# A change to a kernel

A Trainium2 kernel in raw Bass. Each change is traced through the code before it is run; then its result is given, and at the end why.

## The inputs

From the reference program:

~~~python
D_MODEL = 2048
BATCH = 1
SEQ = 256
DEPTH = 1
DEC_BATCH = 8
DEC_SEQ = 8
PAST_LEN = 256
PAGE_SIZE = 128
F32 = jnp.float32
N_META = 16
RMS_EPS = 1e-6
M_H = 4
M_DK = 128
M_DV = 256
M_CHUNK = 64
F_BIAS_INIT = 3.0
A_H = 8
A_DH = 128
IDX_H = 16
IDX_D = 64
TOPK_MAX = 256
Q_BLOCK = 128
REL_BUCKETS = 32
REL_MAX_DIST = 128
PEER_H = 8
PEER_DQ = 256
N_KEYS = 128
N_EXPERTS = N_KEYS * N_KEYS
PEER_TOPK = 16
PEER_BLOCK = 128
IN_SPLITS = (M_H * M_DK, M_H * M_DK, M_H * M_DV, M_H * M_DV, M_H, M_H,
             A_H * A_DH, A_H * A_DH, A_H * A_DH, IDX_H * IDX_D, IDX_D, IDX_H)
P_IN = sum(IN_SPLITS)
MIX = M_H * M_DV + A_H * A_DH
kernel_name = 'mlstm_dsa_peer_hybrid_step'
_drawn_inputs = setup_inputs
def setup_inputs(seed: int = 0) -> dict:
    key = jax.random.key(seed)
    ks = jax.random.split(key, 24)
    n_pages = PAST_LEN // PAGE_SIZE
    n_used = DEC_BATCH * n_pages
    n_pool = n_used + max(1, n_used // 4)
    def nrm(k, shape, s):
        return jax.random.normal(k, shape, F32) * s
    page_table = jax.random.permutation(ks[8], n_pool)[:n_used].reshape(DEC_BATCH, n_pages).astype(jnp.int32)
    return {
        'x_prompt': nrm(ks[0], (BATCH, SEQ, D_MODEL), 1.0),
        'x_sample': nrm(ks[1], (DEC_BATCH, DEC_SEQ, D_MODEL), 1.0),
        'cache_k': nrm(ks[2], (DEPTH, n_pool, PAGE_SIZE, A_H, A_DH), 1.0),
        'cache_v': nrm(ks[3], (DEPTH, n_pool, PAGE_SIZE, A_H, A_DH), 1.0),
        'cache_kidx': nrm(ks[4], (DEPTH, n_pool, PAGE_SIZE, IDX_D), 1.0),
        'state_C': nrm(ks[5], (DEPTH, DEC_BATCH, M_H, M_DK, M_DV), 0.1),
        'state_n': nrm(ks[6], (DEPTH, DEC_BATCH, M_H, M_DK), 0.1),
        'state_m': nrm(ks[7], (DEPTH, DEC_BATCH, M_H), 1.0),
        'page_table': page_table,
        'meta_tokens': nrm(ks[9], (N_META, D_MODEL), 1.0),
        'rel_bias': nrm(ks[10], (REL_BUCKETS, A_H), 0.5),
        'final_norm_g': 1.0 + nrm(ks[11], (D_MODEL,), 0.02),
        'norm1_g': 1.0 + nrm(ks[12], (DEPTH, D_MODEL), 0.02),
        'w_in': nrm(ks[13], (DEPTH, D_MODEL, P_IN), D_MODEL ** -0.5),
        'b_i': nrm(ks[14], (DEPTH, M_H), 0.1),
        'b_f': F_BIAS_INIT + nrm(ks[15], (DEPTH, M_H), 0.1),
        'mh_norm_g': 1.0 + nrm(ks[16], (DEPTH, M_H * M_DV), 0.02),
        'w_out': nrm(ks[17], (DEPTH, MIX, D_MODEL), MIX ** -0.5),
        'norm2_g': 1.0 + nrm(ks[18], (DEPTH, D_MODEL), 0.02),
        'peer_wq': nrm(ks[19], (DEPTH, D_MODEL, PEER_H * PEER_DQ), D_MODEL ** -0.5),
        'peer_k1': nrm(ks[20], (DEPTH, PEER_H, N_KEYS, PEER_DQ // 2), (PEER_DQ // 2) ** -0.5),
        'peer_k2': nrm(ks[21], (DEPTH, PEER_H, N_KEYS, PEER_DQ // 2), (PEER_DQ // 2) ** -0.5),
        'peer_u': nrm(ks[22], (DEPTH, N_EXPERTS, D_MODEL), D_MODEL ** -0.5),
        'peer_v': nrm(ks[23], (DEPTH, N_EXPERTS, D_MODEL), PEER_H ** -0.5),
    }
def setup_inputs(seed=0):
    import zlib
    import numpy as np
    out = dict(_drawn_inputs(seed))
    spreads = {}
    factors = {'final_norm_g': 8.423, 'b_f': 8.0, 'mh_norm_g': 3.107, 'norm2_g': 3.274}
    for name, (base, spread) in spreads.items():
        noise = np.random.default_rng([zlib.crc32(name.encode()), seed]).standard_normal(out[name].shape)
        drawn = base * np.exp(spread * noise) if base else spread * noise
        out[name] = __import__('jax').numpy.asarray(drawn.astype(out[name].dtype))
    for name, factor in factors.items():
        out[name] = (out[name] * factor).astype(out[name].dtype)
    return out
~~~

## The kernel

This version passes the check below. Parts that the changes do not touch are left out, as marked.

~~~python
from contextlib import ExitStack
import numpy as np
import concourse.bass as bass
from concourse import mybir
ALU = mybir.AluOpType
ACT = mybir.ActivationFunctionType
F32 = mybir.dt.float32
I32 = mybir.dt.int32
U32 = mybir.dt.uint32
FR = mybir.dt.float32r
AX_X = mybir.AxisListType.X
P = 128
D = 2048
KC = D // P
META, SEQ, SB, ST = 16, 256, 8, 8
TP = META + SEQ
TS = SB * ST
T = TP + TS
N = SEQ + TS
MH, DK, DV = 4, 128, 256
# ... lines 21 to 30 left out
PH, PK = 8, 16
# ... lines 32 to 53 left out
NG, ND, NW, NF, NH = 4, 4, 6, 7, 4
NQ = 3
HELD = (KC - 2, KC - 1)
RING = KC - len(HELD)
# ... lines 58 to 67 left out
SM = 100
IROWS = MH + IH
def bucket_of(rel):
# ... lines 71 to 73 left out
    scale = np.float32(np.log(128 / half))
    large = half + (np.log(nf / np.float32(half)).astype(np.float32) / scale * np.float32(BUCKETS - half)).astype(np.int32)
# ... lines 76 to 103 left out
    at, packed, col = {}, [], 0
    for name, a in out.items():
        at[name] = (col, a.shape)
# ... lines 107 to 109 left out
def plan_jobs():
# ... lines 111 to 113 left out
    early = [(key, n % 8) for n, key in enumerate(jobs)] + [(("gcols",), 4), (("bias", 0), 5), (("bias", 1), 6)] + [(("bt", h), 4 + h % 4) for h in range(AH)]
# ... lines 115 to 133 left out
    jobs = early + [(key, n % 8) for n, key in enumerate(jobs)]
    lane = 0
    for q in range(SB + 2):
        for key, at_ in (("sL", q), ("sP", q - 1)):
            if 0 <= at_ < SB:
                jobs.append(((key, at_), lane % 6))
# ... lines 140 to 151 left out
    for n, (key, b) in enumerate(jobs):
# ... lines 153 to 155 left out
def build(nc, a, o, consts, const_at):
    JOB, HOME, TURN = plan_jobs()
    ctx = ExitStack()
    base = 16512
    def at(name, offset, shape, dt=F32):
        return nc.alloc_sbuf_tensor_at(name, shape, dt, offset=base + offset, align_bytes=4)
    def sem(name):
        return ctx.enter_context(nc.semaphore(name))
    UV_DR = a["peer_uv"]
    ROUNDS = [PH * PK, PH * PK, PH * PK // 2]
    FIRST = [0, PH * PK, 2 * PH * PK]
    TOTAL = sum(ROUNDS)
    COLS = [P, P, TS]
    def tile_of(r):
        t = 0 if r < FIRST[1] else 1 if r < FIRST[2] else 2
        return t, r - FIRST[t]
    APART = tuple(range(3, PH * PK - 4, 4))
    def sums_by(r):
        return r + 1 - sum(1 for n in APART if n <= r)
    def row_used(eng, r):
        if r in APART:
            eng.wait_ge(S["apart_done"], APART.index(r) + 1)
        else:
            eng.wait_ge(S["acc_done"], sums_by(r))
# ... lines 180 to 182 left out
        part, k = n // KC, n % KC
# ... lines 184 to 191 left out
    def tail_sync(sp, out):
        def full_rows(w, part, rows_=range(KC)):
# ... lines 194 to 198 left out
        def weight_rows(w, part):
            for f, k in ((f, k) for f in range(2) for k in range(KC)):
# ... lines 201 to 203 left out
                last = r - NW - 2 * RING
                if r < NW:
                    full_read(sp, 2 * KC - 1)
                elif last < 0:
                    sp.wait_ge(S["wk_used"], 2 * (KC - 1) + r - NW + 1)
                elif last % KC == KC - 1:
                    take(sp, ("wq", 2, 2 * (last // KC) + 1))
                else:
                    sp.wait_ge(S["wk_used"], 2 * (KC - 1) + 2 * RING + last - last // KC + 1)
                sp.dma_start(wk[r % NW][:], w[P * k:P * k + P, HD * f:HD * f + HD]).then_inc(wk_in[r % NW], 16)
        def broadcast(dst, src, done):
            sp.dma_start(dst[:], bass.AP(tensor=src.tensor, offset=src.offset, ap=[[0, P], [1, D]])).then_inc(S[done], 16)
# ... lines 216 to 218 left out
        full_rows(a["w_out"][0], 0, range(1, 3))
        take(sp, ("sL", SB - 1))
        full_rows(a["w_out"][0], 0, range(3, 6))
        xp, xs = a["x_prompt"][0], a["x_sample"].rearrange("b t d -> (b t) d")
        yp, ys = o["y_prompt"][0], o["y_sample"].rearrange("b t d -> (b t) d")
        take(sp, ("sP", SB - 1))
        full_rows(a["w_out"][0], 0, range(6, KC // 2))
        evacuated(sp, ("sT2",))
        sp.dma_start(h1[0][:], xp[0:P]).then_inc(S["xr_in"], 16)
        full_rows(a["w_out"][0], 0, range(KC // 2, KC))
        broadcast(g2, a["norm2_g"][0], "g2_in")
        full_rows(a["peer_wq"][0], 1, range(KC // 2))
        sp.dma_start(kT12[:], a["keys"].rearrange("d (n k) -> d n k", n=2 * PH)).then_inc(S["keys_in"], 16)
        full_rows(a["peer_wq"][0], 1, range(KC // 2, KC))
        take(sp, ("wq", 0, 3))
        sp.dma_start(h1[1][:], xp[P:2 * P]).then_inc(S["xr_in"], 16)
        for n in range(2):
            sp.dma_start(h1[2][TS * n:TS * n + TS, :], xs).then_inc(S["xr_in"], 16)
        weight_rows(a["w_out"][0], 2)
        weight_rows(a["peer_wq"][0], 3)
        broadcast(gf, a["final_norm_g"], "gf_in")
# ... lines 240 to 249 stand in the diff
            w = COLS[t]
            if r in APART:
                return
            if j == 0:
                if t == 0:
                    banks_idle(pe, ("pS", 0, 3), range(4, 8))
                elif t == 1:
                    banks_idle(pe, ("pS", 2, 3), range(4))
                elif t == 2:
                    pe.wait_ge(S["y_done"], 1)
            if t and j == 0:
                for d in range(4):
                    pe.matmul(accs[t][d][0:w, :], ident[:, 0:w], h1[t][:, 512 * d:512 * d + 512], start=True, stop=False, skip_group_check=True)
# ... lines 263 to 268 stand in the diff
                    pe.matmul(accs[t][d][0:w, :], ident[:, 0:w], h1[t][:, 512 * d:512 * d + 512], start=False, stop=False, skip_group_check=True)
# ... lines 270 to 276 stand in the diff
            for c in range(AH // 2):
                mm = flip(b[:, c * P:(c + 1) * P], outS[:, c * DH:(c + 1) * DH], P)
            close(mm)
        def query(t, q, what):
            b = open_bank((what, t, q))
            evacuated(pe, (("wq" if what == "qt" else "qt"), t, q))
            for n in range(4):
                part = slice((4 * q + n) * P, (4 * q + n + 1) * P)
                if what == "qt":
                    mm = flip(b[:, n * P:(n + 1) * P], qqn[t][:, part], P)
                else:
                    mm = pe.matmul(b[:, n * P:(n + 1) * P], x2T[t][:, 4 * q + n, :], kT12[:, 4 * q + n, :], start=True, stop=True)
            close(mm)
        def first_query(k):
            if k == KC - 4:
                query(0, 0, "qt")
            elif k == KC - 3:
                pe.wait_ge(S["keys_in"], 16)
                query(0, 0, "pS")
            elif k == KC - 2:
                query(0, 1, "qt")
        def product(part, lhs, beside):
            key = ("wo", "wq")[part % 2]
            if part < 2:
# ... lines 301 to 303 left out
                def cell(k, d):
                    n = KC * part + k
                    pe.wait_ge(S["wk_lo"], n + 1)
                    cols = slice(512 * d, 512 * d + 512)
# ... lines 308 to 352 left out
        def project(g, beside):
# ... lines 354 to 359 left out
            for t in tiles:
                for q in range(4):
                    b = open_bank(("xt", t, q))
                    pe.wait_ge(S["x2n_done"], 4 * t + q + 1)
                    for n in range(4):
                        mm = flip(b[:, n * P:(n + 1) * P], x2n[t][:, (4 * q + n) * P:(4 * q + n + 1) * P], P)
# ... lines 366 to 382 left out
        point, done = [0], [0]
        def beside():
            point[0] += 1
            while done[0] < rounds_by(point[0]) - 1:
                add_rows(done[0])
                done[0] += 1
        project(1, beside)
        while done[0] < TOTAL:
            add_rows(done[0])
            done[0] += 1
    def weight_high(act, n):
        act.wait_ge(wf_in[n % NF], 16 * (n // NF + 1))
        if n >= NH:
            full_read(act, n - NH)
        nc.scalar.copy(wfh[n % NH][:], raw_row(n)[:]).then_inc(S["wk_hi"], 1)
    def weight_low(dve, n):
        dve.wait_ge(S["wk_hi"], n + 1)
        nc.vector.tensor_tensor(wfl[n % NF][:], raw_row(n)[:], wfh[n % NH][:].bitcast(F32), ALU.subtract).then_inc(S["wk_lo"], 1)
    def tail_scalar(act, link):
        def exp_gate(t, h):
            act.wait_ge(S["best_done"], PH * t + h + 1)
# ... lines 404 to 411 stand in the diff
            w = COLS[t]
            act.wait_ge(S["sums_ms"], t + 1)
            nc.scalar.activation(ssq[0:w, 0:1], ssq[0:w, 0:1], ACT.Sqrt).then_inc(S["sums_rms"], 1)
        def one_gelu(r):
            t, j = tile_of(r)
            act.wait_ge(S["dot_done"], r + 1)
            dot = dots[t % 2][:, j:j + 1]
            weight = gate[t][:].rearrange("p h k -> p (h k)") if t < 2 else gate2[:]
            nc.scalar.activation(dot, dot, ACT.Gelu).then_inc(S["gelu_done"], 1)
            if t < 2:
                act.wait_ge(S["gate_done"], PH * t + j // PK + 1)
            else:
                act.wait_ge(S["c_rows"], 1)
            act.wait_ge(S["gelu_done"], r + 1)
            nc.scalar.activation(dot, dot, ACT.Copy, scale=weight[:, j:j + 1]).then_inc(S["weight_done"], 1)
            if r not in APART:
                n = sums_by(r) - 1
                if n >= ND:
                    act.wait_ge(S["acc_done"], n - ND + 1)
                act.wait_ge(S["weight_done"], r + 1)
                src = ident if t < 2 else ident2[:]
                nc.scalar.activation(diag[n % ND][:, 0:COLS[t]], src, ACT.Copy, scale=dot).then_inc(S["diag_done"], 1)
            if t and j == 0:
# ... lines 435 to 440 left out
        def project(g, beside):
            tiles = ((0,), (1, 2))[g]
            def squares_of(t, d):
                evacuated(act, ("wo", t, d))
                part = slice(512 * d, 512 * d + 512)
                return nc.scalar.activation(x2n[t][:, part], h1[t][:, part], ACT.Square, accum_out=nst[t][:, d:d + 1])
# ... lines 447 to 492 left out
            else:
                for f in range(2):
                    for _ in range(KC):
                        beside()
                    if f == 0:
                        act.wait_ge(S["e_done"], PH)
# ... lines 499 to 501 left out
            beside()
            for t in tiles:
                for q, what in ((0, "qt"), (1, "qt"), (0, "pS"), (2, "qt"), (1, "pS"), (3, "qt"), (2, "pS"), (3, "pS")):
                    evacuate((what, t, q), (x2T if what == "qt" else sc)[t][:, 4 * q:4 * q + 4, :])
                    if what == "pS":
                        beside()
        project(0, lambda: None)
        exp_gate(0, 0)
        point, done = [0], [0]
        gate_at = {HSTEPS * h - 1: (0, h) for h in range(1, PH)}
        for t in (1, 2):
            gate_at.update({POINTS_B + HSTEPS * (PH * (t - 1) + h) + 5: (t, h) for h in range(PH)})
        def beside():
            point[0] += 1
            while done[0] < min(rounds_by(point[0]), TOTAL):
                one_gelu(done[0])
                done[0] += 1
            if point[0] in gate_at:
                exp_gate(*gate_at[point[0]])
        project(1, beside)
        while done[0] < TOTAL:
            beside()
# ... lines 524 to 529 stand in the diff
            if t == 2:
                pool.wait_ge(S["c_rows"], 1)
            ids = expert2 if t == 2 else expert[t]
            for j in range(ROUNDS[t]):
                r = FIRST[t] + j
                if t < 2 and j % PK == 0:
# ... lines 536 to 543 stand in the diff
        def top_pair(tops, places, src):
            link(nc.vector.max(tops[:, 0:8], src))
            link(nc.vector.max_index(places[:, 0:8], tops[:, 0:8], src))
        def next_pair(tops, places, src):
            link(nc.vector.match_replace(src, tops[:, 0:8], src, GONE))
            link(nc.vector.max(tops[:, 8:16], src))
            link(nc.vector.max_index(places[:, 8:16], tops[:, 8:16], src))
        def key_of(n):
            link(nc.vector.tensor_tensor(equal[:], rows3(placef[:, n, :]), cols3(iota[:, 0:PK]), ALU.is_equal))
            link(nc.vector.tensor_tensor(equal[:], equal[:], cols3(bestf[:, n, :]), ALU.mult))
            link(nc.vector.tensor_reduce(slot[:, n, :], equal[:], AX_X, ALU.add))
        def head_step(t, h, u):
            if u < 2:
                if h % 2 == 0 and u == 0:
                    evacuated(dve, ("pS", t, h // 2))
                top_pair(best[:, u, :], besti[:, u, :], sc[t][:, 2 * h + u, :])
                next_pair(best[:, u, :], besti[:, u, :], sc[t][:, 2 * h + u, :])
            elif u == 2:
                link(nc.vector.tensor_tensor(cand[:].rearrange("p (k j) -> p k j", k=PK), rows3(best[:, 0, :]), cols3(best[:, 1, :]), ALU.add))
                link(nc.vector.tensor_copy(bestf[:], besti[:]))
                top_pair(sums, pair, cand[:])
            elif u == 3:
                next_pair(sums, pair, cand[:])
                nc.vector.tensor_tensor(gate[t][:, h, :], sums[:], sums[:, 0:1].to_broadcast([P, PK]), ALU.subtract).then_inc(S["best_done"], 1)
                link(nc.vector.tensor_scalar(place[:, 0, :], pair[:], 4, None, ALU.logical_shift_right))
                link(nc.vector.tensor_scalar(place[:, 1, :], pair[:], 15, None, ALU.bitwise_and))
                link(nc.vector.tensor_copy(placef[:], place[:]))
            elif u == 4:
                key_of(0)
            else:
                key_of(1)
                nc.vector.scalar_tensor_tensor(expert[t][:, PK * h:PK * h + PK], slot[:, 0, :], float(NK), slot[:, 1, :], ALU.mult, ALU.add).then_inc(S["e_done"], 1)
                dve.wait_ge(S["gate_exp"], PH * t + h + 1)
                link(nc.vector.reciprocal(gsum[t][:, h:h + 1], gsum[t][:, h:h + 1]))
                nc.vector.tensor_scalar(gate[t][:, h, :], gate[t][:, h, :], gsum[t][:, h:h + 1], None, ALU.mult).then_inc(S["gate_done"], 1)
        def halves():
            dve.wait_ge(S["e_done"], PH * 3)
            dve.wait_ge(S["gate_done"], PH * 3)
            flat = gate[2][:].rearrange("p h k -> p (h k)")
            for n in range(2):
                half = slice(TS * n, TS * n + TS)
                link(nc.vector.tensor_copy(gate2[half, :], flat[half, half]))
                ins = nc.vector.tensor_copy(expert2[half, :], expert[2][half, half])
            ins.then_inc(S["c_rows"], 1)
        def row_mean(t):
            w = COLS[t]
            dve.wait_ge(S["sums_sq"], t + 1)
            link(nc.vector.tensor_reduce(yst[0:w, 0:1], ssq[0:w, 0:4], AX_X, ALU.add))
            nc.vector.tensor_scalar(ssq[0:w, 0:1], yst[0:w, 0:1], 1.0 / D, EPS, ALU.mult, ALU.add).then_inc(S["sums_ms"], 1)
        def row_out(t):
            w = COLS[t]
            dve.wait_ge(S["sums_rms"], t + 1)
            link(nc.vector.reciprocal(yst[0:w, 1:2], ssq[0:w, 0:1]))
            dve.wait_ge(S["gf_in"], 16)
# ... lines 598 to 605 stand in the diff
            u = rows_in[r % NG][:, 0:D]
            nc.vector.tensor_tensor_reduce(u, u, x2n[t][:], 1.0, 0.0, ALU.mult, ALU.add, dots[t % 2][:, j:j + 1]).then_inc(S["dot_done"], 1)
        def apart(r):
            n = APART.index(r)
            dve.wait_ge(S["weight_done"], r + 1)
            if n:
                dve.wait_ge(S["apart_done"], n)
            nc.vector.scalar_tensor_tensor(h1[0][:], rows_in[r % NG][:, D:2 * D], dots[0][:, r:r + 1], h1[0][:], ALU.mult, ALU.add).then_inc(S["apart_done"], 1)
        def row_work(r):
            t, j = tile_of(r)
            if t and j == 1:
                row_mean(t - 1)
            if t and j == 2:
                row_out(t - 1)
        def project(g, beside):
            tiles = ((0,), (1, 2))[g]
            def add_input(t, d):
                part = slice(512 * d, 512 * d + 512)
                b = take(dve, ("wo", t, d))
                give(nc.vector.tensor_tensor(h1[t][:, part], h1[t][:, part], b[:], ALU.add), ("wo", t, d))
            if g == 0:
                for n in range(2, KC):
# ... lines 628 to 646 left out
            for t in tiles:
                link(nc.vector.tensor_reduce(nst[t][:, 5:6], nst[t][:, 0:4], AX_X, ALU.add))
                ins = nc.vector.tensor_scalar(nst[t][:, 4:5], nst[t][:, 5:6], 1.0 / D, EPS, ALU.mult, ALU.add)
# ... lines 650 to 653 left out
            for t in tiles:
                link(nc.vector.reciprocal(nst[t][:, 5:6], nst[t][:, 4:5]))
                for q in range(4):
                    part = slice(512 * q, 512 * q + 512)
                    nc.vector.scalar_tensor_tensor(x2n[t][:, part], h1[t][:, part], nst[t][:, 5:6], g2[:, part], ALU.mult, ALU.mult).then_inc(S["x2n_done"], 1)
# ... lines 659 to 681 left out
        left = [(0, h, u) for h in range(1, PH) for u in range(HSTEPS)]
        def beside():
            point[0] += 1
            last = min(rounds_by(point[0]), TOTAL)
            step = True
            while done[0] < last or step:
                r, done[0] = done[0], min(done[0] + 1, last)
                if r < last:
                    one_dot(r)
                    if r - 1 in APART:
                        apart(r - 1)
                if done[0] == last:
                    if left:
                        head_step(*left.pop(0))
                    step = False
                if r < last:
                    row_work(r)
        project(1, beside)
        for t in (1, 2):
            left += [(t, h, u) for h in range(PH) for u in range(HSTEPS)]
            while left:
                beside()
            if t == 2:
# ... lines 705 to 712 stand in the diff
        ident, ones, iota = c0[:, 0:P], c0[:, P:2 * P], c0[:, 2 * P:3 * P]
        gcol = at("gcol", 1536, [P, 56])
        rms1 = at("rms1", 5888, [P, 6])
        small = 7232
        PR = 29696
        CH = T * 4
        projT = at("projT", PR, [P, NJ, T])
        xnat = at("xnat", PR, [P, 3, D])
        WR = PR + NJ * CH
        wring = [at(f"wring{s}", WR + s * 16384, [P, KC, LD]) for s in range(2)]
        mixA, mixB = [at(f"mix{n}", WR + 33024 + 8192 * n, [P, KC, P]) for n in range(2)]
        mixC = at("mixC", WR + 33024 + 16384, [P, KC, TS])
        mix = (mixA, mixB, mixC)
        NR = WR + 33024 + KC * CH
        av_nat = at("av_nat", NR + 16704, [P, 4, AH * DH])
        g1 = at("g1", 8192, [P, D])
        squares = at("squares", 16384, [P, D])
        grow = at("grow", 6016, [56, P])
        xnh = at("xnh", NR + 512, [P, KC, T], FR)
        xnl = at("xnl", WR + 33024, [P, KC, T], FR)
        wh = [at(f"wh{s}", NR + 22016 + 8192 * s, [P, KC, P], FR) for s in range(2)]
# ... lines 734 to 767 left out
        bi = at("bi", small, [MH, 1])
        bf = at("bf", small + 4, [MH, 1])
        m0 = at("m0", small + 8, [MH, SB])
        pages = at("pages", small + 40, [1, SB * 2], I32)
        nrow = at("nrow", small + 104, [SB * MH, P])
        relb = at("relb", small + 616, [BUCKETS, AH])
        npr = at("npr", small + 648, [P, MH])
        nsa = at("nsa", small + 664, [P, SB * MH])
# ... lines 776 to 802 left out
        kT = [at(f"kT{s}", o_, [P, AH, KS]) for s, o_ in enumerate((NR, 113408, PR + 14528))]
        pz = at("pz", 96768, [P, 2, AH, 2 * HS - ST])
        vpage = [at(f"vpage{s}", o_, [P, 2, AH * DH]) for s, o_ in enumerate((PR + 6336, NR + 8448, PR + 22976, PR + 14528))]
# ... lines 806 to 817 left out
        h1 = [at(f"h1_{n}", 8192 + 8192 * n, [P, D]) for n in range(3)]
        rows_in = [at(f"rows_in{n}", 32768 + 16384 * n, [P, 2 * D]) for n in range(NG)]
# ... lines 820 to 822 left out
        wf = [at(f"wf{n}", o_, [P, D]) for n, o_ in enumerate(full_at)]
        wfl = [at(f"wfl{n}", o_, [P, D], FR) for n, o_ in enumerate(full_at)]
        wfh = [at(f"wfh{n}", o_, [P, D], FR) for n, o_ in enumerate((29696, 54272, 46080, 37888))]
        held = [at(f"held{n}", o_, [P, D]) for n, o_ in enumerate((WR + 33024, 162560))]
        lh = at("lh", 16640, [P, KC, P], FR)
        ll = at("ll", 176384, [P, KC, P], FR)
        TK = 124928
        sums = at("sums", TK, [P, PK])
        pair = at("pair", TK + 64, [P, PK], U32)
        best = at("best", TK + 128, [P, 2, PK])
        besti = at("besti", TK + 256, [P, 2, PK], U32)
        bestf = at("bestf", TK + 384, [P, 2, PK])
        place = at("place", TK + 512, [P, 2, PK], U32)
        placef = at("placef", TK + 640, [P, 2, PK])
        slot = at("slot", TK + 768, [P, 2, PK])
        cand = at("cand", TK + 896, [P, PK * PK])
        equal = at("equal", TK + 1920, [P, PK, PK])
        gsum = [at(f"gsum{n}", TK + 2944 + 32 * n, [P, PH]) for n in range(3)]
        ssq = at("ssq", TK + 3040, [P, 4])
        yst = at("yst", TK + 3056, [P, 4])
        nst = [at(f"nst{n}", TK + 3072 + 32 * n, [P, 8]) for n in range(3)]
        ident2 = at("ident2", TK + 3168, [P, TS])
        gf = at("gf", WR + 33024, [P, D])
        mix2 = at("mix2", 128512, [P, KC, P])
        x2n = [at(f"x2n{n}", 154368 + 8192 * n, [P, D]) for n in range(3)]
        x2T = [at(f"x2T{n}", o_, [P, KC, P]) for n, o_ in enumerate((178944, WR + 33024 + 8192, 128512))]
        qqn = [at(f"qqn{n}", o_, [P, D]) for n, o_ in enumerate((187136, 178944, 187136))]
        sc = [at(f"sc{n}", o_, [P, 2 * PH, NK]) for n, o_ in enumerate((187136, 178944, 187136))]
        kT12 = at("kT12", 195328, [P, 2 * PH, NK])
        g2 = at("g2", 203520, [P, D])
        expert = [at(f"expert{n}", 2048 + 512 * n, [P, PH * PK], I32) for n in range(3)]
        gate = [at(f"gate{n}", 3584 + 512 * n, [P, PH, PK]) for n in range(3)]
        dots = [at(f"dots{n}", 5120 + 512 * n, [P, PH * PK]) for n in range(2)]
        expert2 = at("expert2", small, [P, PH * PK // 2], I32)
        gate2 = at("gate2", small + 256, [P, PH * PK // 2])
        bank = [ctx.enter_context(nc.psum_tensor(f"bank{i}", [P, 512], F32)) for i in range(8)]
        accs = [bank[4:8], bank[0:4], bank[4:8]]
        rb_dram = nc.dram_tensor("rb_dram", (AH, RW), F32).ap()
        bank_free = [sem(f"bank_free{i}") for i in range(8)]
        mm_ready = sem("mm_ready")
        S = {n: sem(n) for n in (
            "const_in", "ki_sent", "v_sent", "m_sent", "small_in", "x_in0", "x_in1", "x_in2", "g1_in", "mean_done", "rms_done",
            "gate_rows", "bhot_in", "bt_in", "act_step", "vec_step", "square", "square_used",
            "rnorm_sqrt", "rnorm_done", "xn_done", "xnh_done", "xnl_done", "w_hi", "w_lo", "w_in0", "w_in1",
            "proj_mm", "proj_lo", "proj_hi", "gates", "gates_ln", "rows_done", "rows_exp",
            "decay_done", "decay_raw", "exp_step", "den", "var", "mk_copied", "mix_done", "ssq", "rms", "cout_sent", "c_in", "c_sent",
            "head_zero", "kwz_done", "natk_sent0", "natk_sent1", "out_sent", "row_sent", "relu_used", "logit_done",
            "exp_done", "prob_done", "iqz_zero", "iqz_done", "ki_in", "iqz_half", "sO_done", "pz_zero", "knew_done", "wz_done", "keepS_done",
# ... lines 871 to 877 stand in the diff
        wf_in = [sem(f"wf_in{n}") for n in range(NF)]
        def take(eng, key):
            eng.wait_ge(mm_ready, JOB[key] + 1)
            return bank[HOME[key]]
        def give(ins, key):
            return ins.then_inc(bank_free[HOME[key]], 1)
        def evacuated(eng, key):
            eng.wait_ge(bank_free[HOME[key]], TURN[key] + 1)
        def banks_idle(eng, key, which=range(8)):
            for b in which:
                n = sum(1 for k in JOB if HOME[k] == b and JOB[k] <= JOB[key])
                if n > 0:
                    eng.wait_ge(bank_free[b], n)
        def tile_width(n):
            return SM if n == 1 else P
        def tile_tokens(n):
            return META if n >= 2 and SLOTS[n - 2] in NO_META else 0
        def evacuated_by(n):
            return ("proj_lo", 2 * (n // 4) + n % 4) if n % 4 < 2 else ("proj_hi", 2 * (n // 4) + n % 4 - 1)
        scale_k = float(DK) ** -0.5
        scale_a = float(DH) ** -0.5
        scale_i = float(ID) ** -0.5 * float(IH) ** -0.5
# ... lines 900 to 902 left out
        def _(sp):
            def out(dst, src):
                outs_sent[0] += 1
                sp.dma_start(dst, src).then_inc(S["out_sent"], 16)
# ... lines 907 to 921 left out
            sp.dma_start(g1[:], bass.AP(tensor=g.tensor, offset=g.offset, ap=[[0, P], [1, D]])).then_inc(S["g1_in"], 16)
# ... lines 923 to 946 left out
            src = bass.AP(tensor=rb_dram.tensor, offset=rb_dram.offset, ap=[[1, P], [RW, AH], [1, BTW]])
            sp.dma_start(bt_raw[:], src).then_inc(S["bt_in"], 16)
            for h in range(AH):
                src = bass.AP(tensor=rb_dram.tensor, offset=rb_dram.offset + RW * h + 8, ap=[[1, ST], [1, KS]])
# ... lines 951 to 994 left out
            for i, (_, w_) in enumerate(NAT):
                sp.dma_start(rows_out("kidx", i), nki[0:w_, i, :]).then_inc(S["ki_sent"], 16)
            for i, (_, w_) in enumerate(NAT):
# ... lines 998 to 1035 left out
        def _(pe):
# ... lines 1037 to 1065 left out
            def head_rows(h):
# ... lines 1067 to 1078 left out
                for f in range(2):
                    b = open_bank(("nV", h, f))
                    for j, (c, w) in enumerate(NAT):
                        mm = flip(b[0:w, j * P:(j + 1) * P], projT[:, J_MV + 2 * h + f, c:c + w], P)
                    close(mm)
            def head_sums(h):
                b = open_bank(("nK", h))
                for j, (c, w) in enumerate(NAT):
# ... lines 1087 to 1100 left out
                halves_ = [b[TS // 2 * n:TS // 2 * n + TS // 2, 0:DV + 1] for n in range(2)]
                wide = qz[:].rearrange("p b x -> p (b x)")
                for q in range(SB // 2):
                    for n in range(2):
                        at_ = n * SB // 2 * (TS // 2 + ST) + q * TS // 2
                        pe.matmul(halves_[n], wide[:, at_:at_ + TS // 2], C0[:, n * SB // 2 + q, :], start=(q == 0), stop=False, skip_group_check=True)
                for n in range(2):
                    mm = pe.matmul(halves_[n], gatedS[:, TS // 2 * n:TS // 2 * n + TS // 2], mv_nat[0:TS, 3, :], start=False, stop=True, skip_group_check=True)
                close(mm)
            def head_states(h):
                pe.wait_ge(S["kwz_done"], h + 1)
                for n, q in enumerate(SAMPLE_ORDER):
                    g = SAMPLE_BANK[q]
                    rows_ = slice(TS // 2 * (q // 4), TS // 2 * (q // 4) + TS // 2)
# ... lines 1115 to 1138 left out
            for i, (_, w) in enumerate(XTILES):
# ... lines 1140 to 1148 left out
            for n in range(1, TILES):
# ... lines 1150 to 1153 left out
                if n == HEAD_FIRST - 2:
# ... lines 1155 to 1157 left out
                    for j, (c, w) in enumerate(NAT):
                        mm = flip(b[0:w, MH * j:MH * j + MH], crow[:, c:c + w], MH)
                    for j, (c, w) in enumerate(NTILES):
# ... lines 1161 to 1187 left out
            for i, (c, w) in enumerate(NAT):
                mm = flip(b[0:w, ID * i:ID * i + ID], ikT[0:ID, c:c + w], ID)
            close(mm)
            for i, (c, w) in enumerate(NAT):
# ... lines 1192 to 1299 left out
        def _(act):
            steps = [0]
            def link(ins):
                steps[0] += 1
                ins.then_inc(S["act_step"], 1)
                act.wait_ge(S["act_step"], steps[0])
# ... lines 1306 to 1354 left out
            def head_squares(h):
                b = take(act, ("nK", h))
                nc.scalar.mul(mk_nat[:], b[0:TS, 3 * P:4 * P], scale_k).then_inc(S["mk_copied"], 1)
                for i in range(2):
                    b = take(act, ("mN", h, i))
                    nc.scalar.activation(hst[:, i:i + 1], b[:, DV:DV + 1], ACT.Abs).then_inc(S["den"], 1)
                    nc.scalar.activation(hnorm[i][:], b[:, 0:DV], ACT.Square, accum_out=hst[:, 3 + i:4 + i]).then_inc(S["ssq"], 1)
                b = take(act, ("sN", h))
                nc.scalar.activation(hst[0:TS, 2:3], b[0:TS, DV:DV + 1], ACT.Abs).then_inc(S["den"], 1)
                nc.scalar.activation(hnormS[:], b[0:TS, 0:DV], ACT.Square, accum_out=hst[0:TS, 5:6]).then_inc(S["ssq"], 1)
                b = bank[HOME["nK", h]]
                act.wait_ge(S["decay_done"], 2 * h + 2)
                for j in range(3):
                    w = NAT[j][1]
                    ins = nc.scalar.activation(kw[0:w, j, :], b[0:w, j * P:(j + 1) * P], ACT.Copy, scale=dlast[0:w, j:j + 1])
# ... lines 1370 to 1380 left out
            for n in range(1, TILES + 2):
# ... lines 1382 to 1388 left out
                if n == 4:
                    act.wait_ge(S["gates"], 1)
                    link(nc.scalar.activation(tmp[:], tmp[:], ACT.Exp, scale=-1.0))
                    nc.scalar.activation(tmp[:], tmp[:], ACT.Ln, bias=1.0).then_inc(S["gates_ln"], 1)
                elif n == 9:
                    act.wait_ge(S["rows_done"], 1)
                    nc.scalar.activation(erow[:], mrow[:], ACT.Exp, scale=-1.0)
# ... lines 1396 to 1407 left out
            for i, (_, w) in enumerate(NAT):
                ins = nc.scalar.copy(nki[0:w, i, :], b[0:w, ID * i:ID * i + ID])
            give(ins, ("natki",))
            for i, (_, w) in enumerate(NAT):
# ... lines 1412 to 1414 left out
            for i in range(2):
                for h in range(AH + 3):
                    if h < AH:
                        k = i * AH + h
                        act.wait_ge(S["logit_done"], k + 1)
                        nc.scalar.activation(logit[k % 3][:, 0:SEEN[i]], logit[k % 3][:, 0:SEEN[i]], ACT.Exp, bias=st[:, k % 2:k % 2 + 1], scale=-1.0,
# ... lines 1421 to 1460 left out
        def _(pool):
# ... lines 1462 to 1470 left out
            for h in range(MH):
# ... lines 1472 to 1475 left out
                nc.gpsimd.tensor_tensor(kwz[:], keys_, ends, ALU.mult).then_inc(S["kwz_done"], 1)
# ... lines 1477 to 1480 left out
            for n in range(2):
                rows_ = slice(ID * n, ID * n + ID)
# ... lines 1483 to 1506 left out
        def _(dve):
            steps = [0]
            def link(ins):
                steps[0] += 1
                ins.then_inc(S["vec_step"], 1)
                dve.wait_ge(S["vec_step"], steps[0])
            def row_scale(i):
# ... lines 1514 to 1516 left out
                nc.vector.tensor_scalar(r, r, 1.0 / D, EPS, ALU.mult, ALU.add).then_inc(S["mean_done"], 1)
                dve.wait_ge(S["rms_done"], i + 1)
                link(nc.vector.reciprocal(s, r))
                dve.wait_ge(S["g1_in"], 16)
                nc.vector.scalar_tensor_tensor(xnat[0:w, i, :], xnat[0:w, i, :], s, g1[0:w, :], ALU.mult, ALU.mult).then_inc(S["xn_done"], 1)
# ... lines 1522 to 1528 left out
            def low(n):
                w = tile_width(n)
                dve.wait_ge(S["w_hi"], n)
                part = slice(P * (n % 2), P * (n % 2) + w)
# ... lines 1533 to 1538 left out
            def gate_inputs():
# ... lines 1540 to 1544 left out
                link(nc.vector.tensor_scalar(tmp[:], mrow[:], -1.0, None, ALU.mult))
# ... lines 1546 to 1556 left out
            def index_sum(i, h):
# ... lines 1558 to 1560 left out
                if h == 0:
                    ins = nc.vector.tensor_scalar(keep[i][:, 0:w], relu[k % 3][:, 0:w], wcol[:, i, 0:1], None, ALU.mult)
                else:
                    ins = nc.vector.scalar_tensor_tensor(keep[i][:, 0:w], relu[k % 3][:, 0:w], wcol[:, i, h:h + 1], keep[i][:, 0:w], ALU.mult, ALU.add)
                ins.then_inc(S["relu_used"], 1)
                dve.wait_ge(S["relu_used"], k + 1)
            def best_eight(i, n):
# ... lines 1568 to 1573 left out
                if n == TOPK_P // 8 - 1:
                    link(nc.vector.tensor_scalar(scores, scores, -2.0e38, NEG, ALU.is_gt, ALU.mult))
                    link(nc.vector.tensor_tensor(scores, scores, causal, ALU.add))
            mask = const("decay_p")
            def head_decay(h):
# ... lines 1579 to 1587 left out
                give(nc.vector.tensor_tensor(qz[:, :, 0:ST], projT[:, J_MQ + h, TP:T].rearrange("p (b t) -> p b t", t=ST),
                                             b[:, N:N + TS].rearrange("p (b t) -> p b t", t=ST), ALU.mult), ("mR", h))
# ... lines 1590 to 1592 left out
                for j in range(3):
                    w = NAT[j][1]
                    part = gated[0:w, j, SINCE[j]:SEQ]
                    nc.vector.scalar_tensor_tensor(part, b[0:w, SCORE_AT[j]:SCORE_AT[j] + SEQ - SINCE[j]], scale_k, part, ALU.mult, ALU.mult)
                dve.wait_ge(S["decay_done"], 2 * h + 2)
                give(nc.vector.scalar_tensor_tensor(gatedS[:], b[0:TS, SCORE_AT[3]:SCORE_AT[3] + TS], scale_k, decayS[:], ALU.mult, ALU.mult), ("mS", h))
            def head_norm(h):
# ... lines 1600 to 1602 left out
                link(nc.vector.scalar_tensor_tensor(hst[:, 6:9], hst[:, 0:3], EPS, hst[:, 0:3], ALU.mult, ALU.mult))
                dve.wait_ge(S["ssq"], 3 * (h + 1))
                nc.vector.scalar_tensor_tensor(hst[:, 3:6], hst[:, 3:6], 1.0 / DV, hst[:, 6:9], ALU.mult, ALU.add).then_inc(S["var"], 1)
                dve.wait_ge(S["rms"], h + 1)
                link(nc.vector.reciprocal(hst[:, 9:12], hst[:, 3:6]))
                for i in range(2):
                    give(nc.vector.tensor_scalar(hnorm[i][:], b[i][:, 0:DV], hst[:, 9 + i:10 + i], None, ALU.mult), ("mN", h, i))
                give(nc.vector.tensor_scalar(hnormS[:], b[2][0:TS, 0:DV], hst[0:TS, 11:12], None, ALU.mult), ("sN", h))
            def head_states(h):
                for g, pair in enumerate(((0, 1), (4, 5), (2, 3), (6, 7))):
                    b = take(dve, ("sC", h, g))
                    for q in pair:
                        ins = nc.vector.scalar_tensor_tensor(C0[:, q, 0:DV], C0[:, q, 0:DV], abc[:, q:q + 1], b[:, DV * (q % 2):DV * (q % 2) + DV], ALU.mult, ALU.add)
                    give(ins, ("sC", h, g))
            def head_turns(h):
# ... lines 1618 to 1627 left out
                link(nc.vector.tensor_tensor(state_n, n0[:, :, h], abc[:], ALU.mult))
# ... lines 1629 to 1635 left out
            for n in range(1, TILES + 2):
# ... lines 1637 to 1661 left out
                elif 48 <= n < 56:
# ... lines 1663 to 1665 left out
                    link(nc.vector.tensor_scalar(slot_, slot_, gcol[:, n:n + 1], None, ALU.mult))
                elif n == HEAD_FIRST - 1:
# ... lines 1668 to 1670 left out
                    for j, (_, w) in enumerate(NAT):
                        nc.vector.tensor_copy(ccol[0:w, j, :], b[0:w, MH * j:MH * j + MH])
                    for j, (_, w) in enumerate(NTILES):
# ... lines 1674 to 1693 left out
            for c, w in NTILES:
                nc.vector.tensor_tensor(mix[c // P][:, 0:AH, :], projT[:, J_MV:J_MV + AH, META + c:META + c + w],
                                        projT[:, J_MO:J_MO + AH, META + c:META + c + w], ALU.mult).then_inc(S["mix_done"], 1)
            for i, (_, w) in enumerate(NAT):
# ... lines 1698 to 1708 left out
            for i in range(2):
                if i:
                    dve.wait_ge(S["iqz_zero"], 1)
                    b = take(dve, ("wrep",))
                    give(nc.vector.tensor_tensor(n_block(wz), b[:, 0:TS].rearrange("p (b t) -> p b t", t=ST),
                                                 const("same_t").rearrange("p (b t) -> p b t", t=ST), ALU.mult), ("wrep",))
                    evacuated(dve, ("wrep",))
                    dve.sem_inc(S["wz_done"], 1)
                for h in range(AH + 1):
                    if h < AH:
# ... lines 1719 to 1723 left out
                        give(nc.vector.scalar_tensor_tensor(logit[k % 3][:, 0:w], b[:, 0:w], scale_a, bt[:, h, P - P * i:P - P * i + w], ALU.mult, ALU.add), ("aL", i, h))
# ... lines 1725 to 1727 left out
                    if h:
                        k = i * AH + h - 1
                        dve.wait_ge(S["exp_done"], k + 1)
                        link(nc.vector.reciprocal(st[:, 4 + k % 2:5 + k % 2], st[:, 2 + k % 2:3 + k % 2]))
                        nc.vector.tensor_scalar(logit[k % 3][:, 0:SEEN[i]], logit[k % 3][:, 0:SEEN[i]], st[:, 4 + k % 2:5 + k % 2], None, ALU.mult).then_inc(S["prob_done"], 1)
# ... lines 1733 to 1742 left out
            link(nc.vector.tensor_scalar(keepS[:], scoreS[:], -2.0e38, NEG, ALU.is_gt, ALU.mult))
# ... lines 1744 to 1746 left out
            for q in range(SB + 1):
# ... lines 1748 to 1750 left out
                if q < SB:
# ... lines 1752 to 1754 left out
                    give(nc.vector.scalar_tensor_tensor(logitS[q % 2][:], b[:, 0:KS], scale_a, biasS[:], ALU.mult, ALU.add), ("sL", q))
                    evacuated(dve, ("sL", q))
                    nc.vector.tensor_reduce(stS[:, q % 2:q % 2 + 1], logitS[q % 2][:], AX_X, ALU.max, negate=True).then_inc(S["logitS_done"], 1)
                if q:
                    n = q - 1
                    dve.wait_ge(S["expS_done"], q)
                    link(nc.vector.reciprocal(top8S[:, n % 2:n % 2 + 1], stS[:, 2 + n % 2:3 + n % 2]))
                    nc.vector.tensor_scalar(newS[:, ST * n:ST * n + ST], logitS[n % 2][:, PAST:KS], top8S[:, n % 2:n % 2 + 1], None, ALU.mult)
                    nc.vector.tensor_scalar(logitS[n % 2][:, 0:PAST], logitS[n % 2][:, 0:PAST], top8S[:, n % 2:n % 2 + 1], None, ALU.mult).then_inc(S["probS_done"], 1)
            b = take(dve, ("sQ",))
            for h in range(AH):
                ins = nc.vector.tensor_tensor(pzn[:, h, :].rearrange("p (n t) -> p n t", t=ST),
                                              b[0:TS, head_row_at(h):head_row_at(h) + ST].rearrange("p (a t) -> p a t", a=1).to_broadcast([TS, SB, ST]),
                                              same8[:].rearrange("p (n a) -> p n a", a=1).to_broadcast([TS, SB, ST]), ALU.mult)
# ... lines 1769 to 1775 left out
OUTS = [("y_prompt", (1, SEQ, D)), ("y_sample", (SB, ST, D)),
# ... lines 1777 to 1780 left out
def kernel(**inputs):
# ... lines 1782 to 1794 left out
    small = np.zeros((D, SM), w.dtype)
    small[:, 0:ID] = w[:, C_IK:C_IK + ID]
    small[:, ID:ID + MH] = w[:, C_IG:C_IG + MH]
    small[:, ID + MH:ID + MH + IH] = w[:, C_IW:C_IW + IH]
    small[:, 96:96 + MH] = w[:, C_FG:C_FG + MH]
    arrays["in_w_small"] = small
    a["w_small"] = nc.dram_tensor("in_w_small", small.shape, F32, kind="ExternalInput").ap()
    arrays["in_peer_uv"] = np.concatenate([arrays.pop("in_peer_u")[0], arrays.pop("in_peer_v")[0]], 1)
    a["peer_uv"] = nc.dram_tensor("in_peer_uv", arrays["in_peer_uv"].shape, F32, kind="ExternalInput").ap()
# ... lines 1804 to 1809 left out
    arrays["in_keys"] = np.ascontiguousarray(keys.transpose(3, 0, 1, 2).reshape(P, 2 * PH * NK))
# ... lines 1811 to 1817 left out
~~~

## The check

Each version is built for the chip and then run in the instruction-level simulator with its race detector on. The run must end, and the outputs must be finite and agree with the reference within bounds. A version can fail by a data race, a semaphore race, a deadlock, NaN or inf, wrong values, a read of memory that it has not written, or a refusal by the build. The simulator fills memory that was never written with NaN and refuses most reads of bytes that still belong to an earlier tile.

## Change 1, to the kernel above

~~~diff
--- before.py
+++ after.py
@@ -240,10 +240,14 @@
         for t in range(2):
             sp.wait_ge(S["y_done"], t + 1)
             out(yp[P * t:P * t + P], h1[t][:])
-        for d in range(4):
-            part = slice(512 * d, 512 * d + 512)
-            sp.wait_ge(S["y_done"], 3 + d)
-            out(ys[:, part], h1[2][0:TS, part])
+        for n in range(2):
+            for d in (n, 2 + n):
+                part = slice(512 * d, 512 * d + 512)
+                if d < 2:
+                    sp.wait_ge(S["y_done"], 3 + n)
+                else:
+                    sp.wait_ge(S["y_high"], 1 + n)
+                out(ys[:, part], x2n[2][0:TS, part])
     def tail_tensor(pe, open_bank, close, flip):
         def add_rows(r):
             t, j = tile_of(r)
@@ -263,6 +267,8 @@
             pe.wait_ge(S["diag_done"], sums_by(r))
             pe.wait_ge(row_in[r % NG], 16 * (r // NG + 1))
             last = j == ROUNDS[t] - 1
+            if r == TOTAL - 1:
+                pe.wait_ge(S["last_v"], 16)
             if t == 0 and last:
                 pe.wait_ge(S["apart_done"], len(APART))
                 for d in range(4):
@@ -270,7 +276,10 @@
             for d in range(4):
                 mm = pe.matmul(accs[t][d][0:w, :], diag[(sums_by(r) - 1) % ND][:, 0:w], rows_in[r % NG][:, D + 512 * d:D + 512 * d + 512],
                                start=(r == 0), stop=last, skip_group_check=True)
-            mm.then_inc(S["acc_done"], 1)
+                if r == TOTAL - 1:
+                    mm.then_inc(S["last_sums"], 1)
+            if r < TOTAL - 1:
+                mm.then_inc(S["acc_done"], 1)
         def sample_turn():
             b = open_bank(("sT2",))
             evacuated(pe, ("sO",))
@@ -404,8 +413,11 @@
             nc.scalar.activation(gate[t][:, h, :], gate[t][:, h, :], ACT.Exp, accum_out=gsum[t][:, h:h + 1]).then_inc(S["gate_exp"], 1)
         def row_squares(t):
             w = COLS[t]
-            row_used(act, FIRST[t] + ROUNDS[t] - 1)
+            if t < 2:
+                row_used(act, FIRST[t] + ROUNDS[t] - 1)
             for d in range(4):
+                if t == 2:
+                    act.wait_ge(S["last_sums"], d + 1)
                 ins = nc.scalar.activation(h1[t][0:w, 512 * d:512 * d + 512], accs[t][d][0:w, :], ACT.Square, accum_out=ssq[0:w, d:d + 1])
             ins.then_inc(S["sums_sq"], 1)
         def row_root(t):
@@ -524,6 +536,11 @@
         nc.scalar.activation(nst[0][:, 6:7], ident[:, 0:1], ACT.Sqrt)
         row_squares(2)
         row_root(2)
+        act.wait_ge(S["z_done"], 4)
+        act.wait_ge(S["y_scale"], 1)
+        for d in (2, 3):
+            part = x2n[2][0:TS, 512 * d:512 * d + 512]
+            nc.scalar.activation(part, part, ACT.Copy, scale=yst[0:TS, 1:2]).then_inc(S["y_high"], 1)
     def tail_pool(pool):
         take(pool, ("wq", 0, 3))
         for t in range(3):
@@ -536,8 +553,12 @@
                     pool.wait_ge(S["e_done"], PH * t + j // PK + 1)
                 if r >= NG:
                     row_used(pool, r - NG)
-                nc.gpsimd.indirect_dma_start(out=rows_in[r % NG][:], out_offset=None, in_=UV_DR,
-                                             in_offset=bass.IndirectOffsetOnAxis(ap=ids[:, j:j + 1], axis=0)).then_inc(row_in[r % NG], 16)
+                at_ = bass.IndirectOffsetOnAxis(ap=ids[:, j:j + 1], axis=0)
+                if r < TOTAL - 1:
+                    nc.gpsimd.indirect_dma_start(out=rows_in[r % NG][:], out_offset=None, in_=UV_DR, in_offset=at_).then_inc(row_in[r % NG], 16)
+                else:
+                    nc.gpsimd.indirect_dma_start(out=rows_in[r % NG][:, 0:D], out_offset=None, in_=UV_DR[:, 0:D], in_offset=at_).then_inc(row_in[r % NG], 16)
+                    nc.gpsimd.indirect_dma_start(out=rows_in[r % NG][:, D:2 * D], out_offset=None, in_=UV_DR[:, D:2 * D], in_offset=at_).then_inc(S["last_v"], 16)
     def tail_vector(dve, link):
         rows3 = lambda v: v.rearrange("p (k a) -> p k a", a=1).to_broadcast([P, PK, PK])
         cols3 = lambda v: v.rearrange("p (a k) -> p a k", a=1).to_broadcast([P, PK, PK])
@@ -598,8 +619,22 @@
             for d in range(4):
                 part = slice(512 * d, 512 * d + 512)
                 ins = nc.vector.scalar_tensor_tensor(h1[t][0:w, part], accs[t][d][0:w, :], yst[0:w, 1:2], gf[0:w, part], ALU.mult, ALU.mult)
-                if t == 2 or d == 3:
+                if d == 3:
                     ins.then_inc(S["y_done"], 1)
+        def last_out():
+            dve.wait_ge(S["gf_in"], 16)
+            for d in range(4):
+                part = slice(512 * d, 512 * d + 512)
+                dve.wait_ge(S["last_sums"], d + 1)
+                nc.vector.tensor_tensor(x2n[2][0:TS, part], accs[2][d][0:TS, :], gf[0:TS, part], ALU.mult).then_inc(S["z_done"], 1)
+            row_mean(2)
+            dve.wait_ge(S["sums_rms"], 3)
+            nc.vector.reciprocal(yst[0:TS, 1:2], ssq[0:TS, 0:1]).then_inc(S["y_scale"], 1)
+            dve.wait_ge(S["z_done"], 4)
+            dve.wait_ge(S["y_scale"], 1)
+            for d in range(2):
+                part = x2n[2][0:TS, 512 * d:512 * d + 512]
+                nc.vector.tensor_scalar(part, part, yst[0:TS, 1:2], None, ALU.mult).then_inc(S["y_done"], 1)
         def one_dot(r):
             t, j = tile_of(r)
             dve.wait_ge(row_in[r % NG], 16 * (r // NG + 1))
@@ -705,8 +740,7 @@
                 halves()
         while done[0] < TOTAL:
             beside()
-        row_mean(2)
-        row_out(2)
+        last_out()
     with ctx:
         NC0 = 3 * P
         c0 = at("c0", 0, [P, NC0])
@@ -871,7 +905,7 @@
             "qpad_zero", "qpad_done", "k_in0", "k_in1", "k_in2", "v_in0", "v_in1", "v_in2", "v_in_last", "logitS_done", "expS_done", "probS_done",
             "best_done", "gate_exp", "e_done", "wk_used", "wk_hi", "wk_lo", "lhs_hi", "lhs_lo", "xr_in", "g2_in", "keys_in", "norm_sq", "norm_ms", "norm_rms",
             "x2n_done", "mix_dup", "c_rows",
-            "dot_done", "gelu_done", "gate_done", "weight_done", "diag_done", "acc_done", "apart_done", "sums_sq", "sums_ms", "sums_rms", "y_done", "gf_in",
+            "dot_done", "gelu_done", "gate_done", "weight_done", "diag_done", "acc_done", "apart_done", "sums_sq", "sums_ms", "sums_rms", "y_done", "gf_in", "last_v", "last_sums", "z_done", "y_scale", "y_high",
         )}
         row_in = [sem(f"row_in{n}") for n in range(NG)]
         wk_in = [sem(f"wk_in{n}") for n in range(NW)]
~~~

### Trace

1. The hunks in order.
- tail_sync: the sample output is sent from `x2n[2]` instead of `h1[2]`, in the order d = 0, 2, 1, 3, with waits on `y_done` 3 and 4 and `y_high` 1 and 2.
- add_rows: the last round also waits `last_v` for 16, and each of its four matmuls increments `last_sums`; `acc_done` is skipped there.
- row_squares: tile 2 waits `last_sums` d+1 per bank.
- tail_scalar end: waits `z_done` 4 and `y_scale` 1, then scales parts 2 and 3 of `x2n[2]`.
- tail_pool: the last gather becomes two half-row gathers, the second on `last_v`.
- row_out: `y_done` only at d = 3.
- last_out: new on VectorE; it reads `accs[2]`, `gf`, `ssq`, and writes `x2n[2]`, `yst` and, in row_mean(2), `ssq`.
- Call site: row_mean(2) and row_out(2) are replaced by last_out.
- Semaphores: five new names.

2. Numbers: ROUNDS = 128, 128, 64; FIRST = 0, 128, 256; TOTAL = 320. The last round is r = 319, with t = 2, j = 63, slot 319 % 4 = 3, w = 64. `accs[2]` is `bank[4:8]`.

3. Do waits on `acc_done` still get met? Tensor increments now end at r = 318. Printed waiters: `row_used(pool, r - NG)` reaches r = 315; the diag wait `n - ND + 1` for r = 319 reaches the sum three places before the last; row_squares asks it only for t < 2, that is r = 127 and 255. None needs the missing increment.

4. `y_done`: row_out runs for t = 0 and 1 and gives 1 and 2. last_out gives 3 and 4, from two VectorE instructions in FIFO order. SP waits 1, 2, then 3 for d = 0 and 4 for d = 1. `y_high` gives 1 after part 2 and 2 after part 3; SP waits 1 for d = 2 and 2 for d = 3. Each DMA follows the writer of its own part. The number of `out` calls stays four.

5. The split gather. `row_in[3]` is waited for 16 * (319 // 4 + 1) = 1280; rounds 3, 7, ..., 319 are 80 gathers, so the first half completes that count. The second half puts 16 on `last_v`, a semaphore with one DMA. `one_dot(319)` reads `[:, 0:D]` and needs only the first half. The matmuls read `D + 512 * d` and wait `last_v`. Overwriting slot 3 needs round 315 done: `row_used(pool, 315)` covers PE, and PE's round 315 stands behind the dot of 315 through `diag_done`, `weight_done` and `dot_done`. Ordered on both halves.

6. Is `in_=UV_DR[:, D:2 * D]` read with row pitch 2D and start D? The view's own row step is 2D, and its offset is D. Whether the builder takes the index factor from the view's step or from its shape is not on any printed line, nor does the Trainium skill say. This stays a risk and cannot be a finding.

7. `x2n[2]` as destination: its bytes are 170752 to 178944, and `x2T[0]` starts at 178944; `ll`, from 176384, overlaps them, but its last use is in project(0), before `x2n[2]` is first written. Its last reader as data is `one_dot(319)`. The write waits `last_sums`, which follows `diag_done`, `weight_done`, `gelu_done` and dot 320. That closes the write-after-read. All 64 output rows and 4 parts are written by the z loop before scaling.

8. In-place scaling: VectorE waits `z_done` 4 and `y_scale` 1 before parts 0 and 1; ScalarE waits the same before parts 2 and 3. The parts are disjoint, and `yst[0:TS, 1:2]` is only read. `nc.vector.reciprocal(...)` carries `y_scale`, so its write is visible to both.

9. Deadlock? ScalarE runs row_squares(2), giving `sums_sq` 3; VectorE's row_mean(2) waits that and gives `sums_ms` 3; row_root(2) gives `sums_rms` 3; VectorE then gives `y_scale`; ScalarE goes on. VectorE's z loop waits only on PE. No cycle.

10. Operands: `tensor_tensor(x2n, accs, gf)` has one PSUM input and one SBUF input, both from partition 0, legal. ScalarE's Copy with a `[64, 1]` scale is of a form already used for dots.

11. PSUM banks during the last round. PE writes bank 4, increments `last_sums` to 1, then writes bank 5. Readers of bank 4 wait for 1, so a reader never meets PE in one bank: at trip d they read bank 4+d while PE is at 5+d or beyond.

12. Do the two readers meet each other? ScalarE: `act.wait_ge(S["last_sums"], d + 1)` followed by the Square of `accs[t][d][0:w, :]`. VectorE: `dve.wait_ge(S["last_sums"], d + 1)` followed by `tensor_tensor(..., accs[2][d][0:TS, :], ...)`. For d = 0 both are released by the same value 1 and both read bank 4, partitions 0 to 63, 512 columns. No semaphore passes between them: ScalarE waits nothing from VectorE until row_root(2), after all four Squares, and VectorE waits nothing from ScalarE until row_mean(2), after all four z reads. For d = 3 the same holds in bank 7.

13. Was this ordered earlier? In the old version row_out(2) stood behind `sums_rms` 3, which follows `sums_sq`, so ScalarE had finished all four banks first. That order went with the removed row_out(2) call. For t = 0 and 1 it remains.

14. Is read against read harmless? The Trainium skill's PSUM page says no: ScalarE reading and VectorE reading the same bank and 32-partition quadrant at the same time raises PSUM_COLLISION, reads against reads included, and colliding readers mostly get wrong data. Banks 4 to 7, quadrants 0 and 1, are exposed. Only if the checker ignores pairs of reads does this go unreported.

15. `ssq` and `h1[2]`: ScalarE overwrites `ssq` after `last_sums` 1, which is behind dot 319, itself behind row_out(1) in VectorE's FIFO. `h1[2]` was last read by PE at j = 0 of tile 2. Both close.

16. Weighing: counts, buffers and progress hold. The one unordered pair is ScalarE and VectorE reading bank 4+d on the same semaphore value, practically at once on every schedule. The forecast is a PSUM bank conflict, met first at bank 4. The remaining doubts are whether two reads are reported, and, less likely, the sliced gather source.

Verdict before the run: it fails with a data race (chance of passing: 45 in 100).

### Result

The version was refused by the build.

~~~text
AssertionError: indirect_dma_start: the indexed AP [[4096, 16384], [1, 2048]] (in_ when in_offset is given, out when out_offset is given) must be contiguous. The chip reads each indexed row at base + index * (product of the sizes after the offset axis) and ignores the AP's strides. Index a contiguous view instead, for example flatten the tensor and multiply the indices by the real row stride.
  line 1849, in kernel: build(nc, a, o, consts, const_at)
  line 1494, in build: @block.gpsimd
  line 1539, in _: tail_pool(pool)
  line 560, in tail_pool: nc.gpsimd.indirect_dma_start(out=rows_in[r % NG][:, 0:D], out_offset=None, in_=UV_DR[:, 0:D], in_offset=at_).then_inc(row_in[r % NG], 16)
~~~

## Trying a fix

The message refuses `in_=UV_DR[:, 0:D]`: its AP is [[4096, 16384], [1, 2048]], rows of 2048 taken at a step of 4096. The chip ignores that step and would read at base + index * 2048, half the real pitch. The change's split of the last gather set this off; the next line, `UV_DR[:, D:2 * D]`, has the same slip. A repair needs a contiguous view of 2048-wide rows and indices to match: 2e for the first half and 2e + 1 for the second. `halves()` already builds `expert2` before `c_rows`, which Pool awaits, so both indices belong there. They can lie in the bytes of `place`, no longer used by then. Separately, the unordered bank reads of steps 12 to 14 are real, and one wait on `z_done` orders them.

~~~diff
--- before.py
+++ after.py
@@ -419,4 +419,5 @@
                 if t == 2:
                     act.wait_ge(S["last_sums"], d + 1)
+                    act.wait_ge(S["z_done"], d + 1)
                 ins = nc.scalar.activation(h1[t][0:w, 512 * d:512 * d + 512], accs[t][d][0:w, :], ACT.Square, accum_out=ssq[0:w, d:d + 1])
             ins.then_inc(S["sums_sq"], 1)
@@ -558,6 +559,8 @@
                     nc.gpsimd.indirect_dma_start(out=rows_in[r % NG][:], out_offset=None, in_=UV_DR, in_offset=at_).then_inc(row_in[r % NG], 16)
                 else:
-                    nc.gpsimd.indirect_dma_start(out=rows_in[r % NG][:, 0:D], out_offset=None, in_=UV_DR[:, 0:D], in_offset=at_).then_inc(row_in[r % NG], 16)
-                    nc.gpsimd.indirect_dma_start(out=rows_in[r % NG][:, D:2 * D], out_offset=None, in_=UV_DR[:, D:2 * D], in_offset=at_).then_inc(S["last_v"], 16)
+                    split = UV_DR.rearrange("e (s d) -> (e s) d", s=2)
+                    at_u, at_v = [bass.IndirectOffsetOnAxis(ap=last_ids[:, n:n + 1], axis=0) for n in range(2)]
+                    nc.gpsimd.indirect_dma_start(out=rows_in[r % NG][:, 0:D], out_offset=None, in_=split, in_offset=at_u).then_inc(row_in[r % NG], 16)
+                    nc.gpsimd.indirect_dma_start(out=rows_in[r % NG][:, D:2 * D], out_offset=None, in_=split, in_offset=at_v).then_inc(S["last_v"], 16)
     def tail_vector(dve, link):
         rows3 = lambda v: v.rearrange("p (k a) -> p k a", a=1).to_broadcast([P, PK, PK])
@@ -605,6 +608,8 @@
                 half = slice(TS * n, TS * n + TS)
                 link(nc.vector.tensor_copy(gate2[half, :], flat[half, half]))
-                ins = nc.vector.tensor_copy(expert2[half, :], expert[2][half, half])
-            ins.then_inc(S["c_rows"], 1)
+                link(nc.vector.tensor_copy(expert2[half, :], expert[2][half, half]))
+            last = expert2[:, ROUNDS[2] - 1:ROUNDS[2]]
+            link(nc.vector.tensor_scalar(last_ids[:, 0:1], last, 2.0, None, ALU.mult))
+            nc.vector.tensor_scalar(last_ids[:, 1:2], last, 2.0, 1.0, ALU.mult, ALU.add).then_inc(S["c_rows"], 1)
         def row_mean(t):
             w = COLS[t]
@@ -877,4 +882,5 @@
         nst = [at(f"nst{n}", TK + 3072 + 32 * n, [P, 8]) for n in range(3)]
         ident2 = at("ident2", TK + 3168, [P, TS])
+        last_ids = at("last_ids", TK + 512, [P, 2], I32)
         gf = at("gf", WR + 33024, [P, D])
         mix2 = at("mix2", 128512, [P, KC, P])
~~~

The flattened view is [[2048, 32768], [1, 2048]], so the contiguity test holds. Indices reach at most 32767, exact in fp32, and are complete before `c_rows`. Apart from `vec_step`, which link counts itself, the semaphore counts stay as they were. ScalarE's new wait makes no cycle, since the z loop waits only for `gf_in` and `last_sums`. The remaining risks are the integer operand of `tensor_scalar` at build, the reuse of the bytes of `place`, and a fault in the new tail that the refusal hid. They look small. Chance of passing: 83 in 100.

The patched version passed the check.

The run confirms that the build takes the flattened view and the two index columns, and that the outputs agree; the patched version was not run on a chip. The patch cures the fault and keeps the split gather. It gives up one overlap: ScalarE squares a bank only after VectorE has read it. No run tested the `z_done` wait alone, so whether the checker reports two readers of one bank stays open.

## Why change 1 failed

The deciding rule comes from the builder's message: the chip takes the step from one indexed row to the next from the product of the sizes after the offset axis, not from the view's strides. The kernel before the change kept to it by indexing the whole of `UV_DR`, whose row size and row step are both 4096 values.

The bank pair is a second hazard under the PSUM rule that step 14 gives. Before the change, `row_out(2)` stood behind `sums_rms`, which kept the two readers apart.

On a chip. The build refuses this version, so no program exists and nothing reaches a chip.

The trace in hindsight. Step 6 asked the deciding question, whether the index factor comes "from the view's step or from its shape", and then left it: "This stays a risk and cannot be a finding." The printed code could not supply the builder's rule, but it showed the contrast: every earlier round indexed the whole contiguous `UV_DR`, and the two gathers of the last round alone had a row size unlike their row step. Step 16 then placed this below the PSUM pair, although a refusal by the build comes before any run. Step 5's "Ordered on both halves" concerned order only, not addresses.

Step 3 leaves open which sum is "the last": with `ND` = 4 the diag wait for r = 319 asks `acc_done` for 285. That is three places before the last increment, 288, and four before the last sum, 289. Its conclusion holds.

The pair in steps 12 to 14 is real in the printed code. The build refused the change before any run could show whether the checker reports it. The patched version does not have it: ScalarE waits for `z_done` d + 1, which VectorE gives when it has read bank 4 + d, before it squares that bank.

To carry over. When an indirect DMA indexes a new view of a tensor, such as a column slice, compare the product of the sizes after the offset axis with the real row step. If they differ, the view is not contiguous, and a contiguous one has to be indexed instead: whole rows with the old indices, or a flattened view with indices rescaled to match.
